# A change to a kernel

A Trainium2 kernel in Tile. Each change is traced through the code before it is run; then its result is given, and at the end why.

## The inputs

From the reference program:

~~~python
D_MODEL = 1024
BATCH = 1
SEQ = 256
DEPTH = 2
EPS = 1e-6
NEG_INF = -1e30
HEAD_DIM = 64
ATT_HEADS = 8
ATT_WIDTH = ATT_HEADS * HEAD_DIM
MOBA_BLOCK = 256
MOBA_TOPK = 3
MOBA_Q_CHUNK = 32
ROPE_THETA = 10000.0
CONV_WIDTH = 256
CONV_GROUPS = 4
CONV_KERNEL = 31
GLA_HEADS = 4
GLA_DK = 64
GLA_DV = 64
GLA_KWIDTH = GLA_HEADS * GLA_DK
GLA_VWIDTH = GLA_HEADS * GLA_DV
GLA_GATE_RANK = 16
GLA_TAU = 16.0
GLA_CHUNK = 64
MIX_WIDTH = ATT_WIDTH + CONV_WIDTH + GLA_VWIDTH
IN_WIDTH = 3 * ATT_WIDTH + 2 * CONV_WIDTH + 2 * GLA_KWIDTH + 2 * GLA_VWIDTH + GLA_GATE_RANK
D_FF = 2816
FFN_RES = 0.5
N_MOD = 9
CHUNK = 64
N_MEM = 256
Q_BLOCK = 128
NORM_EPS = 1e-6
NEG_INF_2 = -1e30
A_HEADS = 4
A_DK = 128
A_DV = 128
A_QK = A_HEADS * A_DK
A_V = A_HEADS * A_DV
SHORT_CONV = 4
B_WIDTH = 512
B_BLOCKS = 8
B_BLOCK_DIM = B_WIDTH // B_BLOCKS
B_CONV = 4
LRU_C = 8.0
C_HEADS = 4
C_DK = 64
C_DV = 2 * C_DK
D_HEADS = 4
Q_LORA = 256
KV_LORA = 128
D_NOPE = 64
D_ROPE = 32
D_DV = 128
X_HEADS = 4
def setup_inputs(seed=0):
    out = dict(first_inputs(seed))
    for name, value in second_inputs(seed + 1).items():
        if name != "x":
            out[name + "_2"] = value
    return out
def setup_inputs(seed=0):
    import zlib
    import numpy as np
    out = dict(_drawn_inputs(seed))
    spreads = {}
    factors = {'ffn1_norm': 4.182,
     'mix_norm': 3.017,
     'q_norm': 8.0,
     'k_norm': 8.0,
     'conv_b': 7.437,
     'conv_norm_g': 5.67,
     'conv_norm_b': 8.0,
     'gla_gate_b': 7.625,
     'gla_out_norm': 7.562,
     'ffn2_norm': 4.762,
     'norm_mix_2': 5.161,
     'norm_x_2': 8.0,
     'norm_mem_2': 8.0,
     'x_q_norm_2': 8.0,
     'x_k_norm_2': 8.0,
     'norm_ffn_2': 5.277,
     'ev_o_norm_2': 8.0,
     'ev_conv_b_b_2': 2.903,
     'ev_gate_a_b_2': 8.0,
     'ev_gate_x_b_2': 8.0,
     'od_c_q_norm_2': 8.0,
     'od_c_k_norm_2': 8.0,
     'od_lam_q1_2': 64.0,
     'od_lam_k1_2': 64.0,
     'od_c_sub_norm_2': 64.0,
     'od_q_lat_norm_2': 8.0,
     'od_kv_lat_norm_2': 8.0,
     'od_d_q_norm_2': 21.365,
     'od_d_k_norm_2': 8.0,
     'od_lam_q2_2': 3.559,
     'od_lam_k2_2': 3.521}
    for name, (base, spread) in spreads.items():
        noise = np.random.default_rng([zlib.crc32(name.encode()), seed]).standard_normal(out[name].shape)
        drawn = base * np.exp(spread * noise) if base else spread * noise
        out[name] = __import__('jax').numpy.asarray(drawn.astype(out[name].dtype))
    for name, factor in factors.items():
        out[name] = (out[name] * factor).astype(out[name].dtype)
    return out
~~~

## The kernel

This version passes the check below. Parts that the changes do not touch are left out, as marked.

~~~python
import math
from collections import defaultdict
from contextlib import ExitStack, contextmanager
import numpy as np
import concourse.bass as bass
import concourse.tile as tile
from concourse import mybir
F32 = mybir.dt.float32
F32R = mybir.dt.float32r
BF16 = mybir.dt.bfloat16
I32 = mybir.dt.int32
AF = mybir.ActivationFunctionType
ALU = mybir.AluOpType
AX = mybir.AxisListType
PSUM = bass.MemoryType.PSUM
P = 128
S = 256
D = 1024
NK = D // P
FF = 2816
NF = FF // P
PIECE = 8
PPT = 1
EPS = 1e-6
NEG = -1e30
EXPS, SILUS, GELUS = 6, 18, 11
TABLE_SETS = {AF.Exp: EXPS, AF.Ln: EXPS, AF.Silu: SILUS, AF.Tanh: SILUS, AF.Sin: SILUS, AF.Gelu_apprx_tanh: GELUS}
N_TILES = 550
GRAIN = 3
BANKS = {"pj": 4, "sc": 2, "ms": 2}
def _ceil(a, b):
    return -(-a // b)
def _fm(a):
    return a.reshape(-1, P).T
def _two(a):
    return np.tile(a, 2).reshape(P, 1)
def _rows(a):
    return np.tile(a.reshape(1, -1), (P, 1))
def _taps(a):
    t, c = a.shape
    return a.T.reshape(c // P, P, t).transpose(1, 0, 2).reshape(P, -1)
def _col96(a):
    out = np.zeros((P, 1), a.dtype)
    out[:96, 0] = a
    return out
COLS = (
# ... lines 47 to 63 left out
COL_AT = {}
# ... lines 65 to 68 left out
N_COLS = _at
# ... lines 70 to 116 left out
CONSTS = _constants()
def _pack_block(inp, desc, out):
    if desc is None:
        return
    name, layer, row, pieces = desc
    w = inp[name][layer]
    for to, frm, width in pieces:
        out[:, to : to + width] = w[row : row + P, frm : frm + width]
class Thread:
    def __init__(self, gen):
        self.gen, self.done, self.value = gen, False, None
    def step(self):
        try:
            next(self.gen)
        except StopIteration as e:
            self.done, self.value = True, e.value
        return self.done
class Kernel:
    def __init__(self, ctx, tc, aps):
# ... lines 136 to 140 left out
        pool = lambda name, bufs, **kw: ctx.enter_context(tc.tile_pool(name=name, bufs=bufs, **kw))
# ... lines 142 to 155 left out
    def t(self, pool, shape, dtype, tag, bufs=None):
        self.uid += 1
        kw = {} if bufs is None else {"bufs": bufs}
        return pool.tile(shape, dtype, tag=tag, name=f"{tag}_{self.uid}", **kw)
    def w(self, tag, shape=(P, S), dtype=F32, bufs=None):
        if bufs is None:
            bufs = 2
            if tuple(shape) == (P, S) and dtype == F32:
                tag, bufs = "s", self.shorts
        return self.t(self.ph, list(shape), dtype, tag, bufs)
    def spare(self, i):
        return self.t(self.hm, [P, S], F32, f"m{'hl'[i // 8]}{i % 8}")
    def bank(self, tag="ms"):
        self.live[tag] += 1
        return self.t(self.pps, [P, 512], F32, tag, BANKS[tag])
    def free(self, n=1, tag="pj"):
        self.live[tag] -= n
    def room(self, n=1, tag="pj"):
        for _ in range(200):
            if self.live[tag] + n <= BANKS[tag]:
                break
            yield
    @contextmanager
    def phase(self, name, shorts=14):
        old = self.ph
        self.live = dict.fromkeys(BANKS, 0)
        self.shorts = shorts
        with self.tc.tile_pool(name=name, bufs=1, reuse_waits="tile") as p:
            self.ph = p
            yield
        self.ph = old
    def col(self, name, i=0, n=None):
        at, width = COL_AT[name]
        return self.cols[:, at + i : at + (width if n is None else i + n)]
    def const(self, name):
        return self.cst[name]
    def load_consts(self, group, pool, dtype=None):
        values, at = CONSTS[group]
        c = self.t(pool, list(values.shape), F32, "c_" + group, 1)
        self.nc.sync.dma_start(c, self.aps["consts_" + group])
        if dtype is not None:
            b = self.t(self.cp, list(values.shape), dtype, "b_" + group)
            self.nc.vector.tensor_copy(b, c)
            c = b
        return {k: c[:, a : a + n] for k, (a, n) in at.items()}
    def order_after(self, ins, names):
        dep = mybir.DependencyInfo(mybir.DependencyClass.NoSync, mybir.DependencyReason.DATA)
        for n in names:
            self.tc.add_manual_dep(ins, n, dep, reason="table set")
    def tables(self, which):
        if which == self.table_set:
            return
        nc = self.nc
        load = mybir.InstLoadActFuncSet(name=nc.get_next_instruction_name(), act_func_set_id=which, ins=[], outs=[])
        nc.scalar.add_instruction(load)
        self.order_after(load, self.table_users or ([self.table_load] if self.table_load else []))
        self.table_set, self.table_load, self.table_users = which, load.name, []
    def act(self, out, in_, func, **kw):
        assert TABLE_SETS[func] == self.table_set, (func, self.table_set)
        ins = self.nc.scalar.activation(out, in_, func, **kw).ins
        self.order_after(ins, [self.table_load])
        self.table_users.append(ins.name)
    def hold(self, which):
        while self.table_set != which or self.switching:
            yield
        self.holds += 1
    def release(self):
        self.holds -= 1
    def switch(self, which):
        self.switching = True
        while self.holds:
            yield
        self.switching = False
        self.tables(which)
    def setup(self):
        nc, cp = self.nc, self.cp
        self.cols = self.t(cp, [P, N_COLS], F32, "cols")
        nc.sync.dma_start(self.cols, self.aps["cols"])
        self.eps = self.t(cp, [P, 1], F32, "eps")
        nc.vector.memset(self.eps, EPS)
        self.ones = self.t(cp, [P, P], F32, "ones")
        nc.vector.memset(self.ones, 1.0)
    def load_fm(self, name, pool, tag, bufs=None):
        out = []
        for k in range(NK):
            x = self.t(pool, [P, S], F32, f"{tag}{k}", bufs)
            self.nc.sync.dma_start(x, self.aps[name][k * P : (k + 1) * P])
            out.append(x)
        return out
    def _piece(self):
        nc = self.nc
        q = self.npiece % PPT
        if q == 0:
            assert self.npiece // PPT < N_TILES
            self.raw = self.t(self.rawp, [P, PPT, PIECE * P], F32, "raw")
            nc.sync.dma_start(self.raw, self.aps["wstream"][self.npiece // PPT].rearrange("p (a b) -> p a b", a=PPT))
        wh = self.t(self.wp, [P, PIECE * P], F32R, "wh")
        wl = self.t(self.wp, [P, PIECE * P], F32R, "wl")
        src = self.raw[:, q, :]
        a = nc.scalar.activation(wh, src, AF.Copy).ins
        b = nc.vector.tensor_tensor(wl, src, wh, op=ALU.subtract).ins
        if self.pins:
            self.order_after(a, self.pins[:1])
            self.order_after(b, self.pins[1:])
        self.npiece += 1
        self.ready.append((wh, wl))
    def block(self, name, layer, row, col, n=1):
        if self.nblk % PIECE + n > PIECE:
            pad = PIECE - self.nblk % PIECE
            self.order += [None] * pad
            self.nblk += pad
        i = self.nblk
        while self.npiece * PIECE < min(i + n + 2 * PIECE, N_TILES * PPT * PIECE):
            self._piece()
        for j in range(n):
            self.order.append((name, layer, row, ((0, col + j * P, P),) if isinstance(col, int) else col))
        self.nblk += n
        wh, wl = self.ready[i // PIECE]
        o = (i % PIECE) * P
        return wh[:, o : o + n * P], wl[:, o : o + n * P]
    def mm(self, out, lhsT, rhs, start=True, stop=True):
        self.nc.tensor.matmul(out, lhsT, rhs, start=start, stop=stop, skip_group_check=True)
    def mm3(self, out, a, b, start, stop):
        self.mm(out, a[0], b[0], start, False)
        self.mm(out, a[0], b[1], False, False) if a[0].shape[1] == P else self.mm(out, a[1], b[0], False, False)
        self.mm(out, a[1], b[0], False, stop) if a[0].shape[1] == P else self.mm(out, a[0], b[1], False, stop)
    def split(self, src, tag, bufs=2, pool=None):
        hi = self.t(pool or self.ph, [P, S], F32R, tag + "h", bufs)
        lo = self.t(pool or self.ph, [P, S], F32R, tag + "l", bufs)
        self.nc.scalar.activation(hi, src, AF.Copy)
        self.mark = self.nc.vector.tensor_tensor(lo, src, hi, op=ALU.subtract).ins.name
        return hi, lo
    def split_h(self, src, k):
        hi = self.t(self.xs, [P, S], F32R, f"xh{k}")
        lo = self.t(self.xs, [P, S], F32R, f"xl{k}")
        self.nc.scalar.activation(hi, src, AF.Copy)
        self.nc.vector.tensor_tensor(lo, src, hi, op=ALU.subtract)
        return hi, lo
    def weave(self, main):
        self.threads = []
        m = Thread(main)
        while not m.done or self.threads:
            if not m.done:
                m.step()
            for t in list(self.threads):
                if t.step():
                    self.threads.remove(t)
        return m.value
    def start(self, gen):
        t = Thread(gen)
        self.threads.append(t)
        return t
    def join(self, *threads):
        while not all(t.done for t in threads):
            yield
    def g_proj(self, h, name, layer, col, nk=NK, tag="pj"):
        if tag == "pj":
            yield from self.room()
        ps = self.bank(tag)[:, :S]
        for k in range(nk):
            self.mm3(ps, self.block(name, layer, k * P, col), h[k], k == 0, k == nk - 1)
            if k % GRAIN == GRAIN - 1:
                yield
        return ps
    def proj(self, *args, **kw):
        return self.whole(self.g_proj(*args, **kw))
    def whole(self, g):
        while True:
            try:
                next(g)
            except StopIteration as e:
                return e.value
    def g_proj_tok(self, h, name, layer, col, n, nk=NK):
        yield from self.room(2)
        ps = [self.bank("pj")[:, : n * P] for _ in range(2)]
        for k in range(nk):
            wh, wl = self.block(name, layer, k * P, col, n)
            for t in range(2):
                xh, xl = (a[:, t * P : (t + 1) * P] for a in h[k])
                self.mm(ps[t], xh, wh, k == 0, False)
                self.mm(ps[t], xh, wl, False, False)
                self.mm(ps[t], xl, wh, False, k == nk - 1)
                if n == 4 or t:
                    yield
        return ps
    def square(self, x, k):
        nc = self.nc
        sq = self.t(self.np, [P, S], F32, "sq", 3)
        nc.scalar.activation(sq, x, AF.Square)
        if 0 < k < NK - 2:
            s = self.t(self.np, [P, S], F32, "sqa", 2)
            nc.vector.tensor_tensor(s, self.sqs.pop(), sq, op=ALU.add)
            sq = s
        self.sqs.append(sq)
    def stats(self, out=None, units=0):
        nc = self.nc
        ps = self.bank()[:, :S]
        for n, sq in enumerate(self.sqs):
            self.mm(ps, self.ones, sq, n == 0, n == 2)
        self.sqs = []
        for _ in range(units):
            next(self.filler, None)
        self.rs = self.t(self.np, [P, S], F32, "rs", 1) if out is None else out
        self.act(self.rs, ps, AF.Ln, bias=self.eps, scale=1.0 / D)
        self.act(self.rs, self.rs, AF.Exp, scale=-0.5)
        self.pins = (self.table_users[-1],)
    def normed(self, x, k, gain, shift=None, rs=None, pool=None, tag="x"):
        nc = self.nc
        u = self.t(self.np, [P, S], F32, "u", 2)
# ... lines 365 to 389 left out
    def g_rstd(self, srcs, ones, scale, parts=slice(0, P)):
        nc = self.nc
        sqs = []
        for src, rows in srcs:
# ... lines 394 to 399 left out
        for n, sq in enumerate(sqs):
            self.mm(ss[parts], ones, sq[parts], n == 0, n == len(sqs) - 1)
        yield
        r = self.w("rs")
# ... lines 404 to 408 left out
    def g_rms2(self, srcs, gains, ones, scale, free=0):
        nc = self.nc
        sqs = []
        for src in srcs:
            sq = self.w("rsq")
            nc.scalar.activation(sq, src, AF.Square)
            sqs.append(sq)
        yield from self.hold(EXPS)
        yield
        ss = self.bank()
        for n, sq in enumerate(sqs):
            self.mm(ss[:, n * S : (n + 1) * S], ones, sq, n == 0, True)
        yield
        r = self.w("rs2", (P, 2 * S))
        self.act(r, ss, AF.Ln, bias=self.eps, scale=scale)
        self.act(r, r, AF.Exp, scale=-0.5)
        self.release()
        yield
        out = []
        for n, (src, gain) in enumerate(zip(srcs, gains)):
            o = self.w("rms")
            nc.vector.scalar_tensor_tensor(o, src, gain, r[:, n * S : (n + 1) * S], op0=ALU.mult, op1=ALU.mult)
            out.append(o)
        self.free(free)
        return out
    def g_rms(self, ps, ones, scale, gain, parts=slice(0, P), free=0):
        r = yield from self.g_rstd([(ps, parts)], ones, scale, parts)
        out = self.w("rms")
        self.nc.vector.scalar_tensor_tensor(out[parts], ps, gain, r[parts], op0=ALU.mult, op1=ALU.mult)
        self.free(free)
        return out
    def residual(self, ps, x, f, gate):
        y = x[f]
        if gate is None:
            self.nc.vector.tensor_tensor(y, ps, x[f], op=ALU.add)
        else:
            self.nc.vector.scalar_tensor_tensor(y, ps, gate[:, f : f + 1], x[f], op0=ALU.mult, op1=ALU.add)
        if not self.last:
            self.square(y, f)
        return y
    def accumulators(self):
        b = [self.bank("pj") for _ in range(4)]
        return [b[f % 4][:, (f // 4) * S : (f // 4 + 1) * S] for f in range(NK)]
    def g_out(self, o, order, name, layer, x, gate=None, units=0):
        get = lambda k: o[k].value if isinstance(o[k], Thread) else o[k]
        early, late = order[:-1], order[-1]
        acc, todo, fresh = [None] * 4, [[] for _ in range(4)], set(range(4))
        def add(b):
            if acc[b] is None:
                acc[b] = self.bank("pj")
            for k in todo[b]:
                for half in range(2):
                    self.mm3(acc[b][:, half * S : (half + 1) * S], self.block(name, layer, k * P, (b + 4 * half) * P), get(k),
                             b in fresh, False)
                    fresh.discard(b)
            todo[b] = []
        for k in early:
            if isinstance(o[k], Thread):
                yield from self.join(o[k])
            for b in range(4):
                todo[b].append(k)
                if acc[b] is not None or self.live["pj"] < BANKS["pj"]:
                    add(b)
                    yield
        for b in range(4):
            if acc[b] is None:
                yield from self.room()
                add(b)
        if isinstance(o[late], Thread):
            yield from self.join(o[late])
        for half in range(2):
            for b in range(4):
                f = b + 4 * half
                out = acc[b][:, half * S : (half + 1) * S]
                self.mm3(out, self.block(name, layer, late * P, f * P), get(late), False, True)
                self.residual(out, x, f, gate)
        self.stats(units=units)
        return x
    def ffn(self, x, wi, wo, layer, gain, shift=None, gate=None, between=None, units=0, last=False):
        nc = self.nc
        with self.phase(f"ffn{self.uid}"):
            acc, hs = None, []
            for j in range(NF):
                if j == 0:
                    h, (pa, pb) = self.whole(self.g_first(x, gain, shift, [(wi, layer, 0), (wi, layer, FF)]))
                    self.tables(SILUS)
                else:
                    pa = self.proj(h, wi, layer, j * P, tag="sc")
                    pb = self.proj(h, wi, layer, FF + j * P, tag="ms")
                sa = self.w("sa")
                self.act(sa, pa, AF.Silu)
                m = self.w("m")
                nc.vector.tensor_tensor(m, pb, sa, op=ALU.mult)
                hs.append(self.split(m, "hs", 4))
                if between is not None:
                    between(j)
                if acc is None:
                    self.live["pj"] = 0
                    acc = self.accumulators()
                if 0 < j:
                    for f in range(NK):
                        self.mm3(acc[f], self.block(wo, layer, (j - 1) * P, f * P), hs[j - 1], j == 1 and f < 4, False)
            self.tables(EXPS)
            self.last = last
            for f in range(NK):
                self.mm3(acc[f], self.block(wo, layer, (NF - 1) * P, f * P), hs[-1], False, True)
                self.residual(acc[f], x, f, gate)
            if not last:
                self.stats(units=units)
        return x
    def ada_tile(self, layer, t):
        nc = self.nc
        raw = self.t(self.adaraw, [P, D], F32, "adaraw", self.ada_bufs)
        nc.sync.dma_start(raw, self.aps["adastream"][layer * 72 + t])
        ins = nc.vector.scalar_tensor_tensor(raw, raw, 1.0, self.cact, op0=ALU.mult, op1=ALU.mult,
                                             accum_out=self.mod[layer][t // 8][:, t % 8 : t % 8 + 1]).ins
        if self.mark:
            self.order_after(ins, [self.mark])
    def ada_finish(self, layer, i):
        nc = self.nc
        m = self.mod[layer][i]
        at = COL_AT[f"ada_b{layer}"][0] + 8 * i
        nc.vector.tensor_tensor(m, m, self.cols[:, at : at + 8], op=ALU.add)
        norm = ("ffn1_norm", "mix_norm", "ffn2_norm")[i // 3]
        if i % 3 == 1:
            nc.vector.scalar_tensor_tensor(m, m, 1.0, self.col(f"{norm}{layer}"), op0=ALU.add, op1=ALU.mult)
        elif i % 3 == 2 and i != 5:
            nc.vector.tensor_scalar(m, m, 0.5, None, op0=ALU.mult)
        return m
    def make_ada(self, rows):
        for layer, i in rows:
            self.mod[layer][i] = self.t(self.adap, [P, 8], F32, f"mod{layer}_{i}")
            for t in range(8 * i, 8 * i + 8):
                self.ada_tile(layer, t)
                if t % 8 == 7:
                    self.ada_finish(layer, i)
                yield
    def g_rope_tables(self, name, inv, pool):
        nc = self.nc
# ... lines 548 to 562 left out
        for c in (c1, c2, c3):
            nc.vector.scalar_tensor_tensor(a, n, -c, a, op0=ALU.mult, op1=ALU.add)
        nc.vector.tensor_scalar(a, a, math.pi, -math.pi, op0=ALU.min, op1=ALU.max)
        yield
        sin, cos = (self.t(pool, [P, S], F32, n) for n in ("sin", "cos"))
# ... lines 568 to 589 left out
        return outs
    def g_softmax(self, heads, scale, mask, bias=None):
        nc = self.nc
        spans = [(0, P), (P, 3 * P)] if mask is not None else [(0, S), (S, 2 * S)]
        width = spans[1][1]
        scs, out = [], []
        for q, k in heads:
            sc = self.bank("sc")
            for t, (a, b) in enumerate(spans):
                self.mm(sc[:, a:b], q[:, t * P : (t + 1) * P], k[:, : b - a], t == 0, mask is None or bias is not None)
                if mask is not None and bias is None:
                    self.mm(sc[:, b - P : b], self.bf["ident"], mask, False, True)
            scs.append(sc)
            yield
        for sc in scs:
            src = sc
            if bias is not None:
                src = self.w("scb", (P, width))
                nc.vector.scalar_tensor_tensor(src, bias[0], bias[1], sc[:, :width], op0=ALU.mult, op1=ALU.add)
            mx = self.w("mx", (P, 2), bufs=6)
            for t, (a, b) in enumerate(spans):
                nc.vector.tensor_reduce(mx[:, t : t + 1], src[:, a:b], axis=AX.X, op=ALU.max, negate=True)
            nc.vector.tensor_scalar(mx, mx, scale, None, op0=ALU.mult)
            out.append((src, mx))
        yield
        res = []
        for src, mx in out:
            e = self.w("e", (P, width), bufs=self.n_e)
            sm = self.w("sm", (P, 2), bufs=6)
            for t, (a, b) in enumerate(spans):
                self.act(e[:, a:b], src[:, a:b], AF.Exp, bias=mx[:, t : t + 1], scale=scale,
                                     accum_out=sm[:, t : t + 1])
            res.append((e, sm))
        yield
        for e, sm in res:
            nc.vector.reciprocal(sm, sm)
        return res, spans
    def g_weigh(self, ps, spans, vs, po, parts=(slice(0, P),)):
        nc = self.nc
        width = spans[1][1]
        full = width == 512
        order = [(0, 0), (1, 0), (1, 1)] if not full else [(0, 0), (1, 0), (0, 1), (1, 1)]
        ptss = []
        for p in ps:
            pt = self.bank()
            for i, (t, m) in enumerate(order):
                src = p[:, spans[t][0] + m * P : spans[t][0] + (m + 1) * P]
                nc.tensor.transpose(pt[:, i * P : (i + 1) * P], src, self.const("ident"))
            pts = self.w("pts", (P, width), bufs=3)
            nc.scalar.activation(pts, pt[:, :width], AF.Copy)
            ptss.append(pts)
            yield
        po.append(self.bank()[:, :S])
        outs = [po[0][a] for a in parts]
        for v, pts, out in zip(vs, ptss, outs):
            self.mm(out, v[0], pts[:, :S], True, False)
        for v, pts, out in zip(vs, ptss, outs):
            if full:
                self.mm(out, v[1], pts[:, S:512], False, True)
            else:
                self.mm(out[:, P:S], v[1], pts[:, S : S + P], False, True)
        yield
    def g_attend(self, heads, vs, scale, mask, po, parts=(slice(0, P),)):
        res, spans = yield from self.g_softmax(heads, scale, mask)
        for e, sm in res:
            for t, (a, b) in enumerate(spans):
                self.nc.vector.tensor_scalar(e[:, a:b], e[:, a:b], sm[:, t : t + 1], None, op0=ALU.mult)
        yield
        yield from self.g_weigh([e for e, _ in res], spans, vs, po, parts)
    def mixer(self, x, l):
        with self.phase(f"mix{l}", 20):
            self.n_e = 4
            return self.weave(self.g_mixer(x, l))
    def g_mixer(self, x, l):
        nc = self.nc
        W = "mix_w_in"
        o = [None] * 8
        pad, sr = [], []
        cols = [(W, l, c + i * P) for i in range(2) for c in (1792, 1536)]
        h, ps = yield from self.g_first(x, self.mod[l][4], self.mod[l][3], cols)
        self.tables(SILUS)
        for i in range(2):
            g, a = ps[2 * i], ps[2 * i + 1]
            s = self.w("sg")
            self.act(s, g, AF.Tanh, scale=0.5)
            p = self.w("pad", (P, 30 + S))
            nc.gpsimd.memset(p[:, :30], 0.0)
            nc.vector.scalar_tensor_tensor(p[:, 30:], s, 1.0, a, op0=ALU.add, op1=ALU.mult)
            self.free(2)
            pad.append(p)
        for i in range(2):
            r = yield from self.g_proj(h, W, l, 2816 + i * P)
            s = self.w("sr", bufs=2)
            self.act(s, r, AF.Silu)
            self.free()
            sr.append(s)
        self.tables(EXPS)
        conv = self.start(self.g_conv(pad, l))
        ps = self.bank("pj")
        for k in range(NK):
            c = slice((l * NK + k) * 16, (l * NK + k + 1) * 16)
            self.mm3(ps[:16, :S], (self.smallh[:, c], self.smalll[:, c]), h[k], k == 0, k == NK - 1)
        cg = self.w("cg", bufs=1)
        nc.vector.tensor_copy(cg[:16], ps[:16, :S])
        self.free()
        gates = [self.start(self.g_gla_gate(cg, l, i)) for i in range(2)]
        pv = yield from self.g_proj_tok(h, W, l, 2560, 2)
        vt = []
        for t in range(2):
            v = self.w("cv", bufs=2)
            nc.scalar.activation(v, pv[t], AF.Copy)
            self.free()
            vt.append(v)
        for i in range(2):
            cq = yield from self.g_proj(h, W, l, 2048 + i * P)
            ck = yield from self.g_proj(h, W, l, 2304 + i * P)
            o[6 + i] = self.start(self.g_gla(cq, ck, vt, gates[i], sr[i], l, i))
        pv = yield from self.g_proj_tok(h, W, l, 1024, 4)
        va = []
        for t in range(2):
            v = self.w("va", (P, 512))
            nc.scalar.activation(v, pv[t], AF.Copy)
            self.free()
            va.append(v)
        for i in range(4):
            q = yield from self.g_proj(h, W, l, i * P)
            k = yield from self.g_proj(h, W, l, 512 + i * P)
            o[i] = self.start(self.g_pair(q, k, va, l, i))
        yield from self.join(conv)
        o[4], o[5] = conv.value
        return (yield from self.g_out(o, [6, 7, 4, 5, 0, 1, 2, 3], "mix_w_out", l, x, self.mod[l][5], units=self.units[l, 1]))
    def g_conv(self, pad, l):
        nc = self.nc
        taps = self.w("taps", (P, 62), bufs=1)
        nc.vector.tensor_scalar(taps, self.col(f"conv_w{l}"), 0.5, None, op0=ALU.mult)
        ns = []
        for i in range(2):
            tap = lambda j: taps[:, 31 * i + j : 31 * i + j + 1]
            y = self.w("cy")
            nc.vector.tensor_scalar(y, pad[i][:, :S], tap(0), self.col(f"conv_b{l}", i, 1), op0=ALU.mult, op1=ALU.add)
            for j in range(1, 31):
                nc.vector.scalar_tensor_tensor(y, pad[i][:, j : j + S], tap(j), y, op0=ALU.mult, op1=ALU.add)
                if j % 3 == 2:
                    yield
            pm = self.bank()[:, :S]
            self.mm(pm, self.const("b64"), y)
            yield
            nc.vector.tensor_tensor(y, y, pm, op=ALU.subtract)
            ns.append((yield from self.g_rms(y, self.const("b64"), 1.0, self.col(f"conv_norm_g{l}", i, 1))))
        out = []
        self.tables(SILUS)
        for i in range(2):
            s = self.w("cs")
            self.act(s, ns[i], AF.Silu, bias=self.col(f"conv_norm_b{l}", i, 1))
            ns[i] = s
        self.tables(EXPS)
        for i in range(2):
            out.append(self.split(ns[i], "ob"))
        yield
        return out
    def g_gla_gate(self, cg, l, i):
        nc = self.nc
        pz = self.bank()[:, :S]
        self.mm(pz, self.gatew[:, l * S + i * P : l * S + (i + 1) * P], cg[:16])
        yield
        gb = self.col(f"gla_gate_b{l}", i, 1)
        z = self.w("gz")
        nc.scalar.activation(z, pz, AF.Abs, bias=gb)
        mn = self.w("gmn")
        nc.vector.tensor_scalar(mn, pz, gb, 0.0, op0=ALU.add, op1=ALU.min)
        self.act(z, z, AF.Exp, scale=-1.0)
        self.act(z, z, AF.Ln, bias=1.0)
        yield
        nc.vector.tensor_tensor(mn, mn, z, op=ALU.subtract)
        G = self.w("gG")
        nc.vector.tensor_tensor_scan(G, self.const("scan"), mn, 0.0, op0=ALU.mult, op1=ALU.add)
        yield
        eG, emG, dG = self.w("geG"), self.w("gemG"), self.w("gdG")
        self.act(eG, G, AF.Exp, scale=1.0 / 16.0)
        self.act(emG, G, AF.Exp, scale=-1.0 / 16.0)
        G4 = G.rearrange("p (c t) -> p c t", c=4)
        nc.vector.tensor_tensor(dG.rearrange("p (c t) -> p c t", c=4), G4[:, :, 63:64].broadcast_to([P, 4, 64]), G4,
                                op=ALU.subtract)
        self.act(dG, dG, AF.Exp, scale=1.0 / 16.0)
        yield
        return eG, emG, dG
    def g_gla(self, cq, ck, vt, gate, sr, l, i):
        nc = self.nc
        ident = self.const("ident")
        yield from self.join(gate)
        eG, emG, dG = gate.value
        qt, kt, ke = self.w("gqt"), self.w("gkt"), self.w("gke")
        nc.vector.tensor_tensor(ke, ck, dG, op=ALU.mult)
        nc.vector.scalar_tensor_tensor(qt, cq, 0.125, eG, op0=ALU.mult, op1=ALU.mult)
        nc.vector.tensor_tensor(kt, ck, emG, op=ALU.mult)
        self.free(2)
        yield
        pk = self.bank()[:, :S]
        for t in range(2):
            nc.tensor.transpose(pk[:, t * P : (t + 1) * P], ke[:, t * P : (t + 1) * P], ident)
# ... lines 790 to 793 left out
        for hh in range(2):
# ... lines 795 to 799 left out
            A = self.w("gA")
# ... lines 801 to 831 left out
    def g_pair(self, pq, pk, va, l, i):
        b64 = self.const("b64")
        q, k = yield from self.g_rms2([pq, pk], [self.col(f"q_norm{l}"), self.col(f"k_norm{l}")], b64, 1.0, 2)
        q, k = yield from self.g_rope([q, k], *self.rope1, self.const("half"))
        r = [slice(64 * n, 64 * n + 64) for n in range(2)]
        po = []
        vs = [[va[t][:, i * P + 64 * n : i * P + 64 * n + 64] for t in range(2)] for n in range(2)]
        yield from self.g_attend([(q[a], k[a]) for a in r], vs, 0.125, self.bf["causal"], po, r)
        return self.split(po[0], "oa", 4)
# ... lines 841 to 858 left out
    def g_memory(self, l):
        self.mem = []
        for k in range(NK):
            m = self.w("memt", bufs=2)
            self.nc.sync.dma_start(m, self.aps["memT"][k * P : (k + 1) * P])
            yield
            self.mem.append(self.normed(m, k, self.col(f"norm_mem{l}"), None, self.rmem, self.hm, "m"))
            yield
    def g_filler(self):
        nc = self.nc
        W = "x_wkv_2"
# ... lines 870 to 895 left out
    def g_keys(self, l):
        for kk in self.keys:
            r = yield from self.g_rstd([(kk, slice(0, P))], self.ones, 1.0 / P)
            self.nc.vector.scalar_tensor_tensor(kk, kk, self.col(f"x_k_norm{l}"), r, op0=ALU.mult, op1=ALU.mult)
            yield
    def cross(self, x, l):
        with self.phase(f"cross{l}", 16):
            self.n_e = 3
            return self.weave(self.g_cross(x, l))
    def g_cross(self, x, l):
        ks, vs = self.keys, self.values
        if l == 0:
            self.start(self.g_memory(1))
        def head(ps, i):
            q = yield from self.g_rms(ps, self.ones, 1.0 / P, self.col(f"x_q_norm{l}"), free=1)
            po = []
            yield from self.g_attend([(q, ks[i])], [[v[:, i * P : (i + 1) * P] for v in vs]], P**-0.5, None, po)
            return self.split(po[0], "xo", 4)
        h, ps = yield from self.g_first(x, self.col(f"norm_x{l}"), None, [("x_wq_2", l, i * P) for i in range(4)])
        o = [self.start(head(p, i)) for i, p in enumerate(ps)]
        return (yield from self.g_out(o, [0, 1, 2, 3], "x_wo_2", l, x, units=self.units[2 + l, 1]))
    def g_conv4(self, ps, taps, bias, y):
        nc = self.nc
# ... lines 919 to 931 left out
    def softplus(self, out, z, shape):
        nc = self.nc
        a, u, v = self.w("spa", shape), self.w("spu", shape), self.w("spv", shape)
        nc.scalar.activation(a, z, AF.Abs)
        self.act(a, a, AF.Exp, scale=-1.0)
        nc.vector.tensor_scalar(u, a, 1.0, None, op0=ALU.add)
        self.act(v, u, AF.Ln)
        nc.vector.tensor_scalar(u, u, -1.0, None, op0=ALU.add)
        nc.vector.tensor_tensor(a, a, u, op=ALU.subtract)
        nc.vector.tensor_tensor(v, v, a, op=ALU.add)
        nc.vector.scalar_tensor_tensor(out, z, 0.0, v, op0=ALU.max, op1=ALU.add)
    def even(self, x):
        with self.phase("even", 18):
            return self.weave(self.g_even(x))
    def g_even(self, x):
        nc = self.nc
        W = "ev_w_in_2"
# ... lines 949 to 966 left out
        def short(ps, n, i):
            y = yield from self.g_conv4(ps, self.col("ev_conv_qkv", 4 * (n + i), 4), None, self.w("c4a", bufs=8))
            yield from self.hold(SILUS)
            self.act(y, y, AF.Silu)
            self.release()
            return y
        def operands(i, first=None):
            out = []
            for j, n in enumerate((0, 4, 8)):
                ps = first[j] if first else (yield from self.g_proj(h, W, 0, (n + i) * P))
                out.append(self.start(short(ps, n, i)))
            return out
        def z(i):
            ps = yield from self.g_proj(h, W, 0, 1536 + i * P)
            sz = self.spare(i)
            self.act(sz, ps, AF.Silu)
            self.free()
            return sz
        def pair(ops, i):
            yield from self.switch(SILUS)
            szs = []
            for n in range(2):
                szs.append((yield from z(i + n)))
            for n in range(2):
                yield from self.join(*ops[n])
            return [[t.value for t in ops[n]] + [szs[n]] for n in range(2)]
        def deltas(ops, i):
            yield from self.room()
            po = {"bank": self.bank("pj"), "fresh": True, "left": 2}
            for n in range(2):
                o[i + n] = self.start(self.g_delta(ops[n], gates, i + n, po))
        a = yield from operands(0, first)
        b = yield from operands(1)
        yield from self.join(gates)
        ops = yield from pair([a, b], 0)
        yield from self.switch(EXPS)
# ... lines 1003 to 1017 left out
        yield from self.switch(SILUS)
        yield from self.join(*xb)
        yield from self.switch(GELUS)
        for i in range(4):
# ... lines 1022 to 1028 left out
        for i in range(4):
            o[4 + i] = self.start(self.g_lru(xb[i].value, gel[i], lc, i))
        return (yield from self.g_out(o, [4, 5, 6, 7, 0, 1, 2, 3], "ev_w_out_2", 0, x, units=self.units[2, 0]))
    def g_gates(self, pb):
        nc = self.nc
        rows = self.w("brows", bufs=1)
# ... lines 1035 to 1075 left out
        g, _, ncum, _, _ = gates
# ... lines 1077 to 1112 left out
    def g_lru(self, gates, gel, lc, i):
# ... lines 1114 to 1119 left out
        nc.vector.scalar_tensor_tensor(a2, a2, 1.0, th, op0=ALU.add, op1=ALU.mult)
        nc.vector.tensor_scalar(a2, a2, -0.25, 2.0**-62, op0=ALU.mult, op1=ALU.max)
        yield
        self.act(a2, a2, AF.Ln)
# ... lines 1124 to 1131 left out
    def g_delta(self, ops, gates, i, pair):
# ... lines 1133 to 1141 left out
        _, beta, _, becum, kds = gates.value
# ... lines 1143 to 1151 left out
        for t, n, rows, cc in chunks:
            self.mm(pk[rows, t * 64 : t * 64 + 64], kn[:, cc], kb[:, cc], t == 0, True)
        for t, n, rows, cc in chunks:
# ... lines 1155 to 1161 left out
        NT = self.w("NT", (P, 2, 64))
# ... lines 1163 to 1180 left out
        for t, n, rows, cc in chunks:
# ... lines 1182 to 1207 left out
        for t, n, rows, cc in chunks:
# ... lines 1209 to 1221 left out
        for c, (t, n, rows, cc) in enumerate(chunks):
# ... lines 1223 to 1254 left out
    def odd(self, x):
        with self.phase("odd", 20):
            self.n_e = 6
            return self.weave(self.g_odd(x))
    def g_odd(self, x):
        nc = self.nc
        W = "od_w_in_2"
# ... lines 1262 to 1268 left out
        def kv_latent():
            kv = yield from self.g_rms(pkv, self.ones, 1.0 / P, self.col("od_kv_lat_norm"), free=1)
            return self.split(kv, "kv")
# ... lines 1272 to 1307 left out
        for t in range(2):
# ... lines 1309 to 1311 left out
            vc.append(a)
        yield from self.join(kv, ql, krot)
        kv, ql, krot = kv.value, ql.value, krot.value[0]
        yield from self.room(2)
# ... lines 1316 to 1331 left out
        for i in range(4):
# ... lines 1333 to 1342 left out
            o[i] = self.start(self.g_diff(q, k, vc, dist, lm, sub, i))
        return (yield from self.g_out(o, [4, 5, 6, 0, 1, 2, 7, 3], "od_w_out_2", 0, x, units=self.units[3, 0]))
    def g_q_latent(self, pq):
        r = yield from self.g_rstd([(p, slice(0, P)) for p in pq], self.ones, 1.0 / 256)
        out = []
        for i in range(2):
            a = self.w("qlat")
            self.nc.vector.scalar_tensor_tensor(a, pq[i], self.col("od_q_lat_norm", i, 1), r, op0=ALU.mult, op1=ALU.mult)
            out.append(self.split(a, "ql"))
            self.free()
        yield
        return out
# ... lines 1355 to 1386 left out
        slope = 2.0 ** (-8.0 * (i + 1) / 4)
        r = [slice(64 * n, 64 * n + 64) for n in range(2)]
        res, spans = yield from self.g_softmax([(q[a], k[a]) for a in r], 0.125, self.bf["chunked"], (dist, -8.0 * slope))
        (e1, s1), (e2, s2) = res
        nc.vector.tensor_scalar(s2, s2, lm, None, op0=ALU.mult)
        for t, (a, b) in enumerate(spans):
            nc.vector.tensor_scalar(e2[:, a:b], e2[:, a:b], s2[:, t : t + 1], None, op0=ALU.mult)
            nc.vector.scalar_tensor_tensor(e1[:, a:b], e1[:, a:b], s1[:, t : t + 1], e2[:, a:b],
                                           op0=ALU.mult, op1=ALU.subtract)
        yield
        po = []
        yield from self.g_weigh([e1], spans, [[a[:, i * P : (i + 1) * P] for a in vc]], po)
        on = yield from self.g_rms(po[0], self.ones, 1.0 / P, sub)
        return self.split(on, "yc", 4)
    def g_prepare(self):
        nc = self.nc
        yield from self.g_mem_stats()
        yield from self.g_memory(0)
        self.cst = self.load_consts("both", self.cp)
        self.cst.update(self.load_consts("first", self.adap))
        self.bf = self.load_consts("masks", self.ph, BF16)
        yield
        raw = self.w("smallraw", (P, 320), bufs=1)
        nc.sync.dma_start(raw, self.aps["smallw"])
        self.smallh = self.t(self.cp, [P, 320], F32R, "smallh")
        self.smalll = self.t(self.cp, [P, 320], F32R, "smalll")
        nc.scalar.activation(self.smallh, raw, AF.Copy)
        nc.vector.tensor_tensor(self.smalll, raw, self.smallh, op=ALU.subtract)
        self.gatew = self.t(self.adap, [16, 2 * S], F32, "gatew")
        nc.sync.dma_start(self.gatew, self.aps["gatew"])
        yield
        self.rope1 = yield from self.g_rope_tables("positions", self.const("inv"), self.adap)
    def g_prepare2(self):
        self.rope2 = yield from self.g_rope_tables("positions_2", self.const("inv2"), self.late)
    def run(self, stop=None):
        nc = self.nc
        self.setup()
        self.mod = [[None] * 9, [None] * 9]
        ada_ctx = ExitStack()
        self.adap = ada_ctx.enter_context(self.tc.tile_pool(name="ada", bufs=1))
        self.cact = self.t(self.adap, [P, D], F32, "cact")
        nc.sync.dma_start(self.cact, self.aps["c"].partition_broadcast(P))
        self.tables(SILUS)
        self.act(self.cact, self.cact, AF.Silu)
        self.units = defaultdict(int, {(0, 0): 2, (0, 1): 2, (0, 2): 1, (1, 0): 1, (2, 1): 3, (2, 2): 2, (3, 0): 1})
        self.filler = self.g_filler()
        x = self.load_fm("xT", self.xp, "x")
        with self.tc.tile_pool(name="ada0", bufs=1) as self.adaraw:
            self.ada_bufs = 8
            for _ in self.make_ada([(0, 0), (0, 1)]):
                pass
        self.adaraw, self.ada_bufs = self.adap, 2
        self.tables(EXPS)
        for k in range(NK):
            self.square(x[k], k)
        self.stats()
        def between(gens):
            left = [0.0] * len(gens)
            def go(j):
                for n, (gen, per) in enumerate(gens):
                    left[n] += per / (NF - 1)
                    while left[n] >= 1.0 - 1e-6 or j == NF - 1:
                        left[n] -= 1.0
                        if next(gen, self) is self:
                            break
            return go
        done = lambda name: name == stop
        for l in range(2):
            m = self.mod[l]
            rows = {0: ([(0, i) for i in range(2, 8)], [(0, 8), (1, 0), (1, 1), (1, 2)]),
                    1: ([(1, i) for i in range(3, 8)], [(1, 8)])}[l]
            gens = [[(self.make_ada(r), 8 * len(r))] for r in rows]
            if l == 0:
                gens[0].append((self.g_prepare(), 38))
            x = self.ffn(x, "ffn1_w_in", "ffn1_w_out", l, m[1], m[0], LazyGate(self, l, 2), between(gens[0]), self.units[l, 0],
                         done(f"f1_{l}"))
            if done(f"f1_{l}"):
                break
            x = self.mixer(x, l)
            if done(f"mx_{l}"):
                break
            x = self.ffn(x, "ffn2_w_in", "ffn2_w_out", l, m[7], m[6], LazyGate(self, l, 8), between(gens[1]), self.units[l, 2],
                         done(f"f2_{l}"))
            if done(f"f2_{l}"):
                break
        else:
            ada_ctx.close()
            self.late = self.ctx.enter_context(self.tc.tile_pool(name="late", bufs=1))
            self.cst.update(self.load_consts("second", self.late))
            ada_ctx = ExitStack()
            for l in range(2):
                x = self.even(x) if l == 0 else self.odd(x)
                if done(f"m2_{l}"):
                    break
                x = self.cross(x, l)
                if done(f"xa_{l}"):
                    break
                last = l == 1 or done(f"f3_{l}")
                x = self.ffn(x, "ffn_w_in_2", "ffn_w_out_2", l, self.col(f"norm_ffn{l}"), units=self.units[2 + l, 2], last=last,
                             between=None if l else between([(self.g_prepare2(), 5)]))
                if last:
                    break
        for k in range(NK):
            nc.sync.dma_start(self.aps["out_0_dram"][k * P : (k + 1) * P], x[k])
        ada_ctx.close()
class LazyGate:
    def __init__(self, kernel, layer, i):
        self.k, self.layer, self.i = kernel, layer, i
    def __getitem__(self, key):
        return self.k.mod[self.layer][self.i][key]
def build(stop=None):
    import concourse.bacc as bacc
    nc = bacc.Bacc("TRN2", target_bir_lowering=False, num_devices=1)
    shapes = {
        "wstream": ((N_TILES, P, PPT * PIECE * P), F32),
        "adastream": ((144, P, D), F32),
        "cols": ((P, N_COLS), F32),
        "c": ((D,), F32),
        "xT": ((D, S), F32),
        "memT": ((D, S), F32),
        "positions": ((S,), I32),
        "positions_2": ((S,), I32),
        "smallw": ((P, 320), F32),
        "gatew": ((16, 2 * S), F32),
        "lruw": ((P, 8 * P), F32),
    }
    shapes.update({"consts_" + g: (v.shape, F32) for g, (v, _) in CONSTS.items()})
    aps = {n: nc.dram_tensor(n, s, dt, kind="ExternalInput").ap() for n, (s, dt) in shapes.items()}
    aps["out_0_dram"] = nc.dram_tensor("out_0_dram", (D, S), F32, kind="ExternalOutput").ap()
    with tile.TileContext(nc) as tc, ExitStack() as ctx:
        k = Kernel(ctx, tc, aps)
        k.run(stop)
    return nc, k.order
def arrays(inp, order):
    inp = {n: np.asarray(a) for n, a in inp.items()}
    stream = np.zeros((N_TILES, P, PPT * PIECE * P), np.float32)
    for i, desc in enumerate(order):
        t, b = divmod(i, PPT * PIECE)
        _pack_block(inp, desc, stream[t, :, b * P : (b + 1) * P])
    ada = inp["ada_w"].transpose(0, 2, 1).reshape(144, P, D)
    small = [inp["mix_w_in"][l][:, 3072:3088].reshape(NK, P, 16).transpose(1, 0, 2).reshape(P, -1) for l in range(2)]
    small.append(inp["ev_w_in_2"][0][:, 2048:2056].reshape(NK, P, 8).transpose(1, 0, 2).reshape(P, -1))
    lru = np.zeros((P, 8, P), np.float32)
    for n, name in enumerate(("ev_gate_a_w_2", "ev_gate_x_w_2")):
        for b in range(8):
            o = 64 * (b % 2)
            lru[o : o + 64, 4 * n + b // 2, o : o + 64] = inp[name][0][b]
    return {
# ... lines 1535 to 1547 left out
def kernel(**inputs):
    from concourse.bass_utils import run_bass_kernel_spmd
    nc, order = build()
    r = run_bass_kernel_spmd(nc, [arrays(inputs, order)], core_ids=[0])
    out = np.asarray(r.results[0]["out_0_dram"])
    return np.ascontiguousarray(out.T)[None]
~~~

## The check

Each version is built for the chip and then run in the instruction-level simulator with its race detector on. The run must end, and the outputs must be finite and agree with the reference within bounds. A version can fail by a data race, a semaphore race, a deadlock, NaN or inf, wrong values, a read of memory that it has not written, or a refusal by the build. The simulator fills memory that was never written with NaN and refuses most reads of bytes that still belong to an earlier tile. Tile gives a tile its slot at its first write; tiles of one tag take their slots in the order in which the code first writes them, while other ready work may be reordered; a deadlock over slots is found when the kernel is built.

## Change 1, to the kernel above

~~~diff
--- before.py
+++ after.py
@@ -291,8 +291,8 @@
         self.nc.scalar.activation(hi, src, AF.Copy)
         self.nc.vector.tensor_tensor(lo, src, hi, op=ALU.subtract)
         return hi, lo
-    def weave(self, main):
-        self.threads = []
+    def weave(self, main, *others):
+        self.threads = [Thread(g) for g in others]
         m = Thread(main)
         while not m.done or self.threads:
             if not m.done:
@@ -656,10 +656,14 @@
                 self.nc.vector.tensor_scalar(e[:, a:b], e[:, a:b], sm[:, t : t + 1], None, op0=ALU.mult)
         yield
         yield from self.g_weigh([e for e, _ in res], spans, vs, po, parts)
-    def mixer(self, x, l):
+    def mixer(self, x, l, rows=()):
+        def spread(gen, every):
+            for _ in gen:
+                for _ in range(every):
+                    yield
         with self.phase(f"mix{l}", 20):
             self.n_e = 4
-            return self.weave(self.g_mixer(x, l))
+            return self.weave(self.g_mixer(x, l), spread(self.make_ada(rows), 60 // max(1, len(rows))))
     def g_mixer(self, x, l):
         nc = self.nc
         W = "mix_w_in"
@@ -717,7 +721,7 @@
             o[i] = self.start(self.g_pair(q, k, va, l, i))
         yield from self.join(conv)
         o[4], o[5] = conv.value
-        return (yield from self.g_out(o, [6, 7, 4, 5, 0, 1, 2, 3], "mix_w_out", l, x, self.mod[l][5], units=self.units[l, 1]))
+        return (yield from self.g_out(o, [6, 7, 4, 5, 0, 1, 2, 3], "mix_w_out", l, x, LazyGate(self, l, 5), units=self.units[l, 1]))
     def g_conv(self, pad, l):
         nc = self.nc
         taps = self.w("taps", (P, 62), bufs=1)
@@ -1453,16 +1457,16 @@
         done = lambda name: name == stop
         for l in range(2):
             m = self.mod[l]
-            rows = {0: ([(0, i) for i in range(2, 8)], [(0, 8), (1, 0), (1, 1), (1, 2)]),
-                    1: ([(1, i) for i in range(3, 8)], [(1, 8)])}[l]
-            gens = [[(self.make_ada(r), 8 * len(r))] for r in rows]
+            rows = {0: ([(0, i) for i in (2, 3, 4, 6)], [(0, 5), (0, 7)], [(0, 8), (1, 0), (1, 1), (1, 2)]),
+                    1: ([(1, i) for i in range(3, 8)], [], [(1, 8)])}[l]
+            gens = [[(self.make_ada(r), 8 * len(r))] for r in (rows[0], rows[2])]
             if l == 0:
                 gens[0].append((self.g_prepare(), 38))
             x = self.ffn(x, "ffn1_w_in", "ffn1_w_out", l, m[1], m[0], LazyGate(self, l, 2), between(gens[0]), self.units[l, 0],
                          done(f"f1_{l}"))
             if done(f"f1_{l}"):
                 break
-            x = self.mixer(x, l)
+            x = self.mixer(x, l, rows[1])
             if done(f"mx_{l}"):
                 break
             x = self.ffn(x, "ffn2_w_in", "ffn2_w_out", l, m[7], m[6], LazyGate(self, l, 8), between(gens[1]), self.units[l, 2],
~~~

### Trace

1. The diff, hunk by hunk.
 - `weave(self, main, *others)`: the thread list starts with generators passed in. No memory is touched.
 - `mixer(self, x, l, rows=())`: adds `spread`, which holds a generator for `every` yields after each item, and passes `self.make_ada(rows)` with `60 // max(1, len(rows))`. It touches tags `adaraw` (2 bufs) and `mod0_5`, `mod0_7` in pool `ada`.
 - `g_mixer`: the gate becomes `LazyGate(self, l, 5)`.
 - `run`: for layer 0, rows 5 and 7 leave ffn1 and go to the mixer. For layer 1 the mixer gets an empty list.

2. Does `weave` step the new thread at a fixed rate? Each trip of `while not m.done or self.threads` does one `m.step()` and one `t.step()` per thread. The ada thread therefore advances once per main step while main lives. After main ends, the loop continues until the threads are empty, so all 16 tiles are traced by the end of the mixer, though not necessarily before main's last lines.

3. Names. At the first thread step, `make_ada([(0,5),(0,7)])` binds `self.mod[0][5]` to a fresh `[P, 8]` tile, then traces tile 40, which writes column 0. `gate[:, f : f + 1]` goes through `LazyGate.__getitem__` with a tuple key, which is legal, and the entry is not None by then. The gate at `g_mixer`'s start needs `self.mod[l][4]` and `[3]`. Rows 3 and 4 are still in the ffn1 list `(2, 3, 4, 6)`, and `between` drains that generator at `j == NF - 1`. Row 2, the lazy gate of ffn1, is in the same list and finishes before the residual. These close.

4. Rows 6 and 7 for ffn2: `m[7], m[6]` are evaluated after `self.mixer(...)` returns. Row 6 comes from ffn1, and row 7 comes from the ada thread, which `weave` drains. Both are finished, row 7 through `ada_finish(0, 7)` with `i % 3 == 1`. Row (0,8) stays in ffn2's list behind its `LazyGate`. This closes.

5. Pace of row 5. `every` = 60 // 2 = 30. With `for _ in gen: for _ in range(every): yield`, tile n of the thread is traced at weave step 1 + 30n:
 - column 0 at step 1
 - column 1 at step 31
 - column 2 at step 61
 - column 3 at step 91
 - column 4 at step 121
 - column 7 at step 211, followed by `ada_finish(0, 5)`, which adds the bias.

 Row 7's last tile comes at step 451.

6. How many steps does main take before `self.residual(out, x, f, gate)`? `g_proj` yields at k = 2 and 5, which is 2 per projection. `g_proj_tok` yields 8 times with n = 2 (t = 1 only) and 16 times with n = 4.
 - `g_first`, whose lines are left out, does four projections. At the same grain that would be about 8, but the figure is not printed.
 - Two `sr` projections: 4.
 - Token projection for `vt`: 8.
 - Four cq/ck projections: 8.
 - Token projection for `va`: 16.
 - Eight q/k projections: 16.

 The printed part sums to 52, and to about 60 with `g_first`.

7. Do the waits stretch that to 211? `room()` waits only while `live["pj"]` is full. A `g_pair` frees its two banks after the three yields of `g_rms2`, while the next q and k cost four yields, so pair waits are short. A `g_gla` frees two banks right after `join(gate)`, and a gate has five yields. `conv` yields at j = 2, 5, ..., 29, ten per half, plus one after the mean and those of `g_rstd`. That is roughly 30 in all, started near step 12 and over near step 45, before main reaches `join(conv)`.

8. `g_out`: seven early entries times four banks give at most 28 yields, plus joins. `o[6]` and `o[7]` (`g_gla`, partly left out) start near steps 30 to 35 and overlap the 32 yields of the `va` and q/k projections. The last pair's thread has 3 yields in `g_rms2`, some in `g_rope` (left out), 4 in `g_softmax` (two heads, then two more), 1 in `g_attend` and 3 in `g_weigh`. That is about a dozen, which overlap `g_out`'s own 28. The final loop over `half` and `b` has no yield. The residuals are therefore traced near step 100 to 130. The left-out generators would have to add some 80 blocking steps to reach 211, and nothing printed points that way.

9. What does the residual read then? Near step 110 the tile `mod0_5` holds columns 0 to 3, as raw sums without the `ada_b0` bias. The loop reads `gate[:, f : f + 1]` for f = 0..7 in one unbroken run. Columns 0 to 3 lack the bias. Columns 4 or 5 to 7 have no writer traced yet. Tile orders accesses by trace order, so the later `accum_out` writes become write-after-read and are held behind the reads. No schedule brings them earlier.

10. Could those bytes hold something else? Tag `mod0_5` is unique in pool `ada`, which stays open from the start, and `ada0` is a separate pool. No earlier tile owned the slot. The bytes were never written and carry the simulator's NaN fill. `scalar_tensor_tensor` would take them as its per-partition scalar.

11. Other new places. The `adaraw` ring has 2 slots, and each tile is a DMA, an in-place product and a release, with no circular wait. `order_after(ins, [self.mark])` names an earlier-traced Vector instruction on the same engine, so no cycle forms. The added op works in SBUF with fp32 operands, which is legal on VectorE. Its in-place output matches its input exactly in address and step, so it is not the partial overlap that the Trainium skill's VectorE page warns about. SBUF tags and sizes are unchanged. For layer 1, `rows[1]` is empty: `60 // 1` is computed, `make_ada([])` ends at once, and row (1,5) is made in full in ffn1.

12. Weighing. The deciding fault is the pace: 30 yields per tile against a main generator of roughly 110 steps, so the mixer's gate is read before half its columns exist. The missing bias on the early columns (wrong values) is read first but passes silently. The reads of unwritten columns 4 to 7 are what the check would meet first. The residual doubt is the number of yields in the left-out generators and whether the report names the unwritten read or the NaN. The forecast is a read of never-written memory.

Verdict before the run: it reads memory that it has not written, or goes out of bounds (chance of passing: 10 in 100).

### Result

The version read memory that it had not written, or went out of bounds.

~~~text
RuntimeError: Attempt to read data for sbuf tensor mod0_5_552_2881 (id: 500) accessed memory that's uninitialized
~~~

## Trying a fix

Steps 5 to 9 found it: `mod0_5_552_2881` (id 500) is the gate tile `mod0_5`, numbered 552 by `t`, read before all eight columns exist. The repair must finish row 5 before the residual loop; a join there guarantees it, and a pace of 6 keeps tiles spread.

~~~diff
--- before.py
+++ after.py
@@ -450,5 +450,5 @@
         b = [self.bank("pj") for _ in range(4)]
         return [b[f % 4][:, (f // 4) * S : (f // 4 + 1) * S] for f in range(NK)]
-    def g_out(self, o, order, name, layer, x, gate=None, units=0):
+    def g_out(self, o, order, name, layer, x, gate=None, units=0, after=()):
         get = lambda k: o[k].value if isinstance(o[k], Thread) else o[k]
         early, late = order[:-1], order[-1]
@@ -477,4 +477,5 @@
         if isinstance(o[late], Thread):
             yield from self.join(o[late])
+        yield from self.join(*after)
         for half in range(2):
             for b in range(4):
@@ -664,8 +665,9 @@
         with self.phase(f"mix{l}", 20):
             self.n_e = 4
-            return self.weave(self.g_mixer(x, l), spread(self.make_ada(rows), 60 // max(1, len(rows))))
+            return self.weave(self.g_mixer(x, l), spread(self.make_ada(rows), 12 // max(1, len(rows))))
     def g_mixer(self, x, l):
         nc = self.nc
         W = "mix_w_in"
+        rows = list(self.threads)
         o = [None] * 8
         pad, sr = [], []
@@ -722,5 +724,5 @@
         yield from self.join(conv)
         o[4], o[5] = conv.value
-        return (yield from self.g_out(o, [6, 7, 4, 5, 0, 1, 2, 3], "mix_w_out", l, x, LazyGate(self, l, 5), units=self.units[l, 1]))
+        return (yield from self.g_out(o, [6, 7, 4, 5, 0, 1, 2, 3], "mix_w_out", l, x, LazyGate(self, l, 5), units=self.units[l, 1], after=rows))
     def g_conv(self, pad, l):
         nc = self.nc
~~~

The main generator first runs with only the ada thread in `self.threads`, so the join covers all 16 products and both `ada_finish` calls before any residual. At 6 yields per tile the last product comes at weave step 91. That thread takes no PSUM bank and cannot block main; layer 1 joins an empty generator. SBUF totals stay the same. The remaining risk is a slot order among two `adaraw` buffers and the earlier marks, which looks small. Chance of passing: 88 in 100.

The patched version passed the check.

The run confirms that the patched version passes; it was not run on a chip. The join cures the fault, since the whole thread is traced before the first residual. It covers more than needed: row 7, which only ffn2 reads. The run does not tell the pace of 6 and the join apart: the pace would trace row 5's last column at step 43, ahead of the residual if its estimated place holds. The try's "cannot block main" holds for PSUM banks only: the new join makes main wait, while the code is traced, until that thread ends at step 97, should main arrive sooner. Given up is the spread after step 91. No other printed gate needs mending.

## Why change 1 failed

A tile's producers must be traced before its consumer, because Tile takes dependencies in trace order: a write traced later is placed behind the read. A step rate in `weave` gives that order only if the step counts happen to come out so, and `LazyGate` only looks up the entry in `mod`. Before the change, ffn1 built row 5 and drained it at `j == NF - 1`, ahead of the mixer.

A chip would be harmed too (not run): by the code's own order it would scale by leftover bytes and unbiased columns.

The trace in hindsight. The forecast was right, and by the right cause. Step 5 decided it: columns at 1 + 30n, the last at 211, against a main generator that never joins that thread.

Step 7 is false in one count: "a gate has five yields". `g_gla_gate` has four: after the matmul, after `Ln`, after the scan and after `dG`. Step 8 places the starts of `o[6]` and `o[7]` near steps 30 to 35, but step 6's own counts give about 24 and 28 if no wait comes between (8 for `g_first`, 4, 8, then 4 per pair of projections). Step 3 speaks of the gate at `g_mixer`'s start, but `self.mod[l][4]` and `[3]` are the gain and the shift passed to `g_first`. Step 12's "before half its columns exist" does not fit step 9, where four of the eight exist near step 110. None of these slips changes the conclusion.

The residual's position, "near step 100 to 130", leaned on an estimate of `g_first` and on the unseen yields of `g_rstd`, `g_rope` and `g_gla`. The counts of steps 6 and 8 alone come to about 88, when three columns have been traced. The failing run shows only that it came before all columns were written; the message does not name the column. It settles the doubt between an unwritten read and NaN. The missing bias that step 9 found is gone in the patched version, since the join also covers `ada_finish`.

To carry over. When a producer moves into a generator woven beside its consumer, check that every write the consumer needs is traced before its read. Joining or draining the generator ensures this whatever the step counts are; a step rate does so only while the counts hold. A lazy lookup finds the tile as soon as it is bound, before its columns are complete.
